# Extra TensorE matmuls ahead of four of the layer-input transposes, and an earlier weight split on VectorE in the attention phase

A Trainium2 kernel in raw Bass, reviewed for correctness before it was run.

## The reference

~~~python
import math
import jax, jax.numpy as jnp
from jax import lax
import numpy as np
D_MODEL = 1024
BATCH = 1
SEQ = 256
DEPTH = 2
MIX_WIDTH = D_MODEL
ATT_WIDTH = MIX_WIDTH // 2
FOURIER_WIDTH = MIX_WIDTH - ATT_WIDTH
N_HEADS = 8
HEAD_DIM = ATT_WIDTH // (2 * N_HEADS)
V_HEAD_DIM = 2 * HEAD_DIM
N_FGROUPS = 4
FGROUP_DIM = FOURIER_WIDTH // N_FGROUPS
IN_COLS = 3 * ATT_WIDTH + FOURIER_WIDTH
D_FF = ((8 * D_MODEL + 3 * 256 - 1) // (3 * 256)) * 256
Q_BLOCK = 128
LN_EPS = 1e-5
SUBLN_EPS = 1e-5
ALPHA = (2.0 * DEPTH) ** 0.25
BETA = (8.0 * DEPTH) ** -0.25
LAMBDA_STD = 0.1
def layer_norm(x, g, b):
    x32 = x.astype(jnp.float32)
    mu = jnp.mean(x32, axis=-1, keepdims=True)
    var = jnp.mean(jnp.square(x32 - mu), axis=-1, keepdims=True)
    return ((x32 - mu) * lax.rsqrt(var + LN_EPS) * g + b).astype(x.dtype)
def lambda_init_fn(layer_idx):
    return 0.8 - 0.6 * math.exp(-0.3 * layer_idx)
def diff_attention(q, k, v, lam, lam_init, subln_g):
    B, S = q.shape[0], q.shape[1]
    nb = S // Q_BLOCK
    slopes = jnp.exp2(-8.0 * jnp.arange(1, N_HEADS + 1, dtype=jnp.float32) / N_HEADS)
    kpos = jnp.arange(S, dtype=jnp.float32)
    scale = HEAD_DIM ** -0.5
    qb = q.reshape(B, nb, Q_BLOCK, N_HEADS, 2, HEAD_DIM).transpose(1, 0, 2, 3, 4, 5)
    starts = jnp.arange(nb, dtype=jnp.float32) * Q_BLOCK
    def block(args):
        qi, start = args
        s = jnp.einsum('bqhcd,bkhcd->bhcqk', qi, k).astype(jnp.float32) * scale
        qpos = start + jnp.arange(Q_BLOCK, dtype=jnp.float32)
        dist = jnp.abs(qpos[:, None] - kpos[None, :])
        s = s - slopes[:, None, None, None] * dist[None, None]
        p = jax.nn.softmax(s, axis=-1)
        a = p[:, :, 0] - lam * p[:, :, 1]
        o = jnp.einsum('bhqk,bkhd->bqhd', a.astype(v.dtype), v).astype(jnp.float32)
        o = o * lax.rsqrt(jnp.mean(jnp.square(o), axis=-1, keepdims=True) + SUBLN_EPS)
        o = o * subln_g * (1.0 - lam_init)
        return o.astype(v.dtype)
    out = lax.map(block, (qb, starts))
    return out.transpose(1, 0, 2, 3, 4).reshape(B, S, N_HEADS * V_HEAD_DIM)
def fourier_mix(u, w_f, b_f):
    B, S = u.shape[0], u.shape[1]
    ug = u.reshape(B, S, N_FGROUPS, FGROUP_DIM).astype(jnp.float32)
    f = jnp.fft.fft(ug, axis=3, norm='ortho')
    f = jnp.fft.fft(f, axis=1, norm='ortho').real.astype(u.dtype)
    y = jnp.einsum('bsgc,gcd->bsgd', f, w_f)
    return y.reshape(B, S, FOURIER_WIDTH) + b_f
def swiglu(h, w_gu, w_down):
    gu = jnp.einsum('bsd,df->bsf', h, w_gu)
    g, up = gu[..., :D_FF], gu[..., D_FF:]
    return jnp.einsum('bsf,fd->bsd', jax.nn.silu(g) * up, w_down)
def first_inputs(seed: int = 0) -> dict:
    key = jax.random.key(seed)
    ks = jax.random.split(key, 16)
    f32 = jnp.float32
    nrm = lambda k, shape: jax.random.normal(k, shape, f32)
    return {
        'x': nrm(ks[0], (BATCH, SEQ, D_MODEL)),
        'ln_in_g': 1.0 + 0.01 * nrm(ks[1], (D_MODEL,)),
        'ln_in_b': 0.01 * nrm(ks[2], (D_MODEL,)),
        'w_in': nrm(ks[3], (DEPTH, D_MODEL, IN_COLS)) * D_MODEL ** -0.5,
        'lam_params': LAMBDA_STD * nrm(ks[4], (DEPTH, 4, HEAD_DIM)),
        'subln_g': 1.0 + 0.01 * nrm(ks[5], (DEPTH, V_HEAD_DIM)),
        'w_f': nrm(ks[6], (DEPTH, N_FGROUPS, FGROUP_DIM, FGROUP_DIM)) * FGROUP_DIM ** -0.5,
        'b_f': 0.01 * nrm(ks[7], (DEPTH, FOURIER_WIDTH)),
        'w_o': nrm(ks[8], (DEPTH, MIX_WIDTH, D_MODEL)) * (MIX_WIDTH ** -0.5 * BETA),
        'ln1_g': 1.0 + 0.01 * nrm(ks[9], (DEPTH, D_MODEL)),
        'ln1_b': 0.01 * nrm(ks[10], (DEPTH, D_MODEL)),
        'w_gu': nrm(ks[11], (DEPTH, D_MODEL, 2 * D_FF)) * D_MODEL ** -0.5,
        'w_down': nrm(ks[12], (DEPTH, D_FF, D_MODEL)) * (D_FF ** -0.5 * BETA),
        'ln2_g': 1.0 + 0.01 * nrm(ks[13], (DEPTH, D_MODEL)),
        'ln2_b': 0.01 * nrm(ks[14], (DEPTH, D_MODEL)),
    }
def first_block(x, ln_in_g, ln_in_b, w_in, lam_params, subln_g, w_f, b_f, w_o,
              ln1_g, ln1_b, w_gu, w_down, ln2_g, ln2_b):
    B, S = x.shape[0], x.shape[1]
    h = layer_norm(x, ln_in_g, ln_in_b)
    for l in range(DEPTH):
        lam_init = lambda_init_fn(l)
        proj = jnp.einsum('bsd,de->bse', h, w_in[l])
        q = proj[..., :ATT_WIDTH].reshape(B, S, N_HEADS, 2, HEAD_DIM)
        k = proj[..., ATT_WIDTH:2 * ATT_WIDTH].reshape(B, S, N_HEADS, 2, HEAD_DIM)
        v = proj[..., 2 * ATT_WIDTH:3 * ATT_WIDTH].reshape(B, S, N_HEADS, V_HEAD_DIM)
        u = proj[..., 3 * ATT_WIDTH:]
        lp = lam_params[l].astype(jnp.float32)
        lam = jnp.exp(jnp.sum(lp[0] * lp[1])) - jnp.exp(jnp.sum(lp[2] * lp[3])) + lam_init
        a = diff_attention(q, k, v, lam, lam_init, subln_g[l])
        f = fourier_mix(u, w_f[l], b_f[l])
        mix = jnp.einsum('bse,ed->bsd', jnp.concatenate([a, f], axis=-1), w_o[l])
        h = layer_norm(ALPHA * h + mix, ln1_g[l], ln1_b[l])
        h = layer_norm(ALPHA * h + swiglu(h, w_gu[l], w_down[l]), ln2_g[l], ln2_b[l])
    return h
DEPTH_2 = 1
N_ATTN_HEADS = 8
HEAD_DIM_2 = 64
ATTN_WIDTH = N_ATTN_HEADS * HEAD_DIM_2
N_CONV_GROUPS = 8
CONV_GROUP_DIM = 64
CONV_WIDTH = N_CONV_GROUPS * CONV_GROUP_DIM
CONV_KSIZE = 3
D_FF_2 = 2816
N_SUBLAYERS = 3
N_MOD = 3
EPS = 1e-6
FFN_RES_WEIGHT = 0.5
MIX_IN_WIDTH = 3 * CONV_WIDTH + 3 * ATTN_WIDTH + 2 * D_MODEL
def rmsnorm(x, g):
    xf = x.astype(jnp.float32)
    inv = lax.rsqrt(jnp.mean(xf * xf, axis=-1, keepdims=True) + EPS)
    return (xf * inv).astype(x.dtype) * g
def modulate(x, shift, scale):
    return x * (1 + scale[:, None, :]) + shift[:, None, :]
def swiglu_2(x, w_gu, w_down):
    g, u = jnp.split(x @ w_gu, 2, axis=-1)
    return (jax.nn.silu(g) * u) @ w_down
def short_conv(b_gate, c_gate, xin, conv_w):
    v = c_gate * xin
    S = v.shape[1]
    vp = jnp.pad(v, ((0, 0), (CONV_KSIZE - 1, 0), (0, 0)))
    y = conv_w[0] * vp[:, 0:S, :]
    for k in range(1, CONV_KSIZE):
        y = y + conv_w[k] * vp[:, k:k + S, :]
    return b_gate * y
def stick_breaking_attention(q, k, v):
    S = q.shape[2]
    scale = HEAD_DIM_2 ** -0.5
    qf = q.astype(jnp.float32)
    kf = k.astype(jnp.float32)
    vf = v.astype(jnp.float32)
    outs = []
    for i in range(S // Q_BLOCK):
        start = i * Q_BLOCK
        end = start + Q_BLOCK
        q_blk = qf[:, :, start:end, :]
        k_c = kf[:, :, :end, :]
        v_c = vf[:, :, :end, :]
        z = jnp.einsum('bhqd,bhkd->bhqk', q_blk, k_c) * scale
        t_pos = start + jnp.arange(Q_BLOCK)
        s_pos = jnp.arange(end)
        valid = s_pos[None, :] < t_pos[:, None]
        sp = jnp.where(valid, jax.nn.softplus(z), 0.0)
        rem = lax.cumsum(sp, axis=3, reverse=True) - sp
        log_a = jax.nn.log_sigmoid(z) - rem
        a = jnp.where(valid, jnp.exp(log_a), 0.0)
        outs.append(jnp.einsum('bhqk,bhkd->bhqd', a, v_c))
    return jnp.concatenate(outs, axis=2).astype(q.dtype)
def mixer(u, w_mix_in, b_merge, conv_w, w_conv_out, w_attn_out, w_out):
    B, S, _ = u.shape
    proj = u @ w_mix_in
    idx = [CONV_WIDTH, 2 * CONV_WIDTH, 3 * CONV_WIDTH,
           3 * CONV_WIDTH + ATTN_WIDTH, 3 * CONV_WIDTH + 2 * ATTN_WIDTH,
           3 * CONV_WIDTH + 3 * ATTN_WIDTH, 3 * CONV_WIDTH + 3 * ATTN_WIDTH + D_MODEL]
    cb, cc, cx, q, k, v, ga, gb = jnp.split(proj, idx, axis=-1)
    ya = short_conv(cb, cc, cx, conv_w) @ w_conv_out
    def heads(t):
        return t.reshape(B, S, N_ATTN_HEADS, HEAD_DIM_2).transpose(0, 2, 1, 3)
    o = stick_breaking_attention(heads(q), heads(k), heads(v))
    o = o.transpose(0, 2, 1, 3).reshape(B, S, ATTN_WIDTH)
    yb = o @ w_attn_out
    merged = jax.nn.sigmoid(ga + b_merge[0]) * ya + jax.nn.sigmoid(gb + b_merge[1]) * yb
    return merged @ w_out
def second_inputs(seed: int = 0) -> dict:
    key = jax.random.key(seed)
    ks = jax.random.split(key, 24)
    f32 = jnp.float32
    L, D = DEPTH_2, D_MODEL
    def nrm(k, shape, s):
        return jax.random.normal(k, shape, f32) * s
    return {
        "x": nrm(ks[0], (BATCH, SEQ, D), 1.0),
        "c": nrm(ks[1], (BATCH, D), 1.0),
        "w_ada": nrm(ks[2], (L, D, N_SUBLAYERS * N_MOD * D), 0.5 * D ** -0.5),
        "b_ada": nrm(ks[3], (L, N_SUBLAYERS * N_MOD * D), 0.02),
        "norm1_g": 1.0 + nrm(ks[4], (L, D), 0.02),
        "ffn1_w_gu": nrm(ks[5], (L, D, 2 * D_FF_2), D ** -0.5),
        "ffn1_w_down": nrm(ks[6], (L, D_FF_2, D), D_FF_2 ** -0.5),
        "norm2_g": 1.0 + nrm(ks[7], (L, D), 0.02),
        "w_mix_in": nrm(ks[8], (L, D, MIX_IN_WIDTH), D ** -0.5),
        "b_merge": nrm(ks[9], (L, 2, D), 0.02),
        "conv_w": nrm(ks[10], (L, CONV_KSIZE, CONV_WIDTH), CONV_KSIZE ** -0.5),
        "w_conv_out": nrm(ks[11], (L, CONV_WIDTH, D), CONV_WIDTH ** -0.5),
        "w_attn_out": nrm(ks[12], (L, ATTN_WIDTH, D), ATTN_WIDTH ** -0.5),
        "w_out": nrm(ks[13], (L, D, D), D ** -0.5),
        "norm3_g": 1.0 + nrm(ks[14], (L, D), 0.02),
        "ffn2_w_gu": nrm(ks[15], (L, D, 2 * D_FF_2), D ** -0.5),
        "ffn2_w_down": nrm(ks[16], (L, D_FF_2, D), D_FF_2 ** -0.5),
        "final_g": 1.0 + nrm(ks[17], (D,), 0.02),
    }
def second_block(x, c, w_ada, b_ada, norm1_g, ffn1_w_gu, ffn1_w_down, norm2_g,
              w_mix_in, b_merge, conv_w, w_conv_out, w_attn_out, w_out,
              norm3_g, ffn2_w_gu, ffn2_w_down, final_g):
    B = x.shape[0]
    c_act = jax.nn.silu(c)
    h = x
    for l in range(DEPTH_2):
        mod = (c_act @ w_ada[l] + b_ada[l]).reshape(B, N_SUBLAYERS, N_MOD, D_MODEL)
        u = modulate(rmsnorm(h, norm1_g[l]), mod[:, 0, 0], mod[:, 0, 1])
        h = h + FFN_RES_WEIGHT * mod[:, 0, 2][:, None, :] * swiglu_2(u, ffn1_w_gu[l], ffn1_w_down[l])
        u = modulate(rmsnorm(h, norm2_g[l]), mod[:, 1, 0], mod[:, 1, 1])
        y = mixer(u, w_mix_in[l], b_merge[l], conv_w[l], w_conv_out[l], w_attn_out[l], w_out[l])
        h = h + mod[:, 1, 2][:, None, :] * y
        u = modulate(rmsnorm(h, norm3_g[l]), mod[:, 2, 0], mod[:, 2, 1])
        h = h + FFN_RES_WEIGHT * mod[:, 2, 2][:, None, :] * swiglu_2(u, ffn2_w_gu[l], ffn2_w_down[l])
    return rmsnorm(h, final_g)
def setup_inputs(seed=0):
    out = dict(first_inputs(seed))
    for name, value in second_inputs(seed + 1).items():
        if name != "x":
            out[name + "_2"] = value
    return out
def reference(
    x, ln_in_g, ln_in_b, w_in, lam_params, subln_g, w_f, b_f, w_o, ln1_g, ln1_b, w_gu, w_down,
    ln2_g, ln2_b, c_2, w_ada_2, b_ada_2, norm1_g_2, ffn1_w_gu_2, ffn1_w_down_2, norm2_g_2,
    w_mix_in_2, b_merge_2, conv_w_2, w_conv_out_2, w_attn_out_2, w_out_2, norm3_g_2,
    ffn2_w_gu_2, ffn2_w_down_2, final_g_2,
):
    x = first_block(
        x, ln_in_g, ln_in_b, w_in, lam_params, subln_g, w_f, b_f, w_o, ln1_g, ln1_b, w_gu,
        w_down, ln2_g, ln2_b,
    )
    return second_block(
        x, c_2, w_ada_2, b_ada_2, norm1_g_2, ffn1_w_gu_2, ffn1_w_down_2, norm2_g_2, w_mix_in_2,
        b_merge_2, conv_w_2, w_conv_out_2, w_attn_out_2, w_out_2, norm3_g_2, ffn2_w_gu_2,
        ffn2_w_down_2, final_g_2,
    )
_drawn_inputs = setup_inputs
def setup_inputs(seed=0):
    import zlib
    import numpy as np
    out = dict(_drawn_inputs(seed))
    spreads = {}
    factors = {'ln_in_g': 4.515,
     'ln_in_b': 3.253,
     'lam_params': 4.548,
     'subln_g': 8.0,
     'b_f': 8.0,
     'ln1_g': 3.511,
     'ln1_b': 3.409,
     'ln2_g': 3.604,
     'ln2_b': 3.498,
     'norm1_g_2': 8.0,
     'norm2_g_2': 7.262,
     'b_merge_2': 8.0,
     'norm3_g_2': 64.0,
     'final_g_2': 7.961,
     'w_attn_out_2': 3.144}
    for name, (base, spread) in spreads.items():
        noise = np.random.default_rng([zlib.crc32(name.encode()), seed]).standard_normal(out[name].shape)
        drawn = base * np.exp(spread * noise) if base else spread * noise
        out[name] = __import__('jax').numpy.asarray(drawn.astype(out[name].dtype))
    for name, factor in factors.items():
        out[name] = (out[name] * factor).astype(out[name].dtype)
    return out
~~~

## The kernel before

This version passed the check below.

Parts that the change does not touch are left out, as marked.

~~~python
import math
from contextlib import ExitStack
import numpy as np
import concourse.bass as bass
from concourse import mybir
F32 = mybir.dt.float32
F32R = mybir.dt.float32r
ALU = mybir.AluOpType
ACT = mybir.ActivationFunctionType
AX_X = mybir.AxisListType.X
P = 128
S = 256
D = 1024
KT = D // P
DEPTH = 2
HEADS = 8
ATT = 512
HD = 32
VD = 64
GROUPS = 4
FF = 2816
FT = FF // (2 * P)
SLOTS = 3
CH = 2048
LAYER_CHUNKS = 8 + 4 + 3 * FT
MIX_CHUNKS = 20 + 2 + 2 + 4
N_CHUNKS = DEPTH * LAYER_CHUNKS + 2 * 3 * FT + MIX_CHUNKS
ADA_COLS = 384
ADA_TILES = 9 * D // ADA_COLS
ADA_STEPS = FT - 3
MODS = 3 * KT
SHIFT_SCALE = 2 * KT
HALF = 512
ALPHA = (2.0 * DEPTH) ** 0.25
LN_EPS = 1e-5
SUBLN_EPS = 1e-5
RMS_EPS = 1e-6
LN1_G, LN1_B, LN2_G, LN2_B, B_F, SUBLN, ONE_MINUS_LI, LAM_INIT, LAM_ROWS = 0, 8, 16, 24, 32, 36, 37, 38, 39
LAYER_COLS = LAM_ROWS + 4 * HD
LNI_G, LNI_B, C_COL, B_ADA, NORM_G, B_MERGE, CONV_W = 0, 8, 16, 24, 96, 120, 136
COMMON_COLS = CONV_W + 12
IDENT, TRI, ONES, MASK, DFT_S, DFT_C, DIST, Q_SCALE = 0, 128, 256, 384, 768, 1280, 1536, 2048
CONST_COLS = Q_SCALE + 4
LN_ROWS, GATE_ROWS, FINAL_ROW = 0, 10, 13
WORK = 10888
COS = S // 2 + 1
HUGE = 3.0e38
V0, V1, U0, U1, Q0, K0, Q1, K1, O0, G0 = 0, 1, 2, 3, 4, 5, 6, 7, 8, 12
def fused_blocks(nc, x, stream, ada, w_f, layer_params, common_params, rows, consts32, out):
    with ExitStack() as ctx:
        def sb(name, shape, dt=F32):
            return ctx.enter_context(nc.sbuf_tensor(name, shape, dt))
        def sem(name):
            return ctx.enter_context(nc.semaphore(name))
# ... lines 55 to 61 left out
        x_full = sb("x_full", [P, 4, S])
        x_hi = sb("x_hi", [P, KT, S], F32R)
        x_lo = sb("x_lo", [P, KT, S], F32R)
        mix_hi = sb("mix_hi", [P, KT, S], F32R)
# ... lines 66 to 68 left out
        tables = sb("tables", [P, 3, GROUPS * P])
        ones_r = sb("ones_r", [P, P], F32R)
        lp = [sb(f"lp{l}", [P, LAYER_COLS]) for l in range(DEPTH)]
        cp = sb("cp", [P, COMMON_COLS])
# ... lines 73 to 136 left out
        B = [ctx.enter_context(nc.psum_tensor(f"bank{i}", [P, 512], F32)) for i in range(8)]
        RES = B[4:8]
        SCORES = B[4:8]
        XT = B[2:6]
# ... lines 141 to 243 left out
        MIX_T = (DEPTH * LAYER_CHUNKS + 3 * FT) // SLOTS
        FFN1_T = DEPTH * LAYER_CHUNKS // SLOTS
        assert LAYER_CHUNKS % SLOTS == 0 and (3 * FT) % SLOTS == 0
        LT = LAYER_CHUNKS // SLOTS
# ... lines 248 to 271 left out
        def _(pool):
# ... lines 273 to 298 left out
                    nc.gpsimd.tensor_tensor(head_rstd[:, f, :], head_var[:, f, :], neg_half, ALU.pow)\
                        .then_inc(head_rstd_ready, 1)
            def ada_tiles(f):
                first = ADA_STEPS * f
                pool.dma_start(ada_raw, ada[first]).then_inc(ada_landed, 16)
                with pool.Fori(first + 1, first + ADA_STEPS) as a:
                    pool.wait_ge(ada_step, KT * a)
                    pool.dma_start(ada_raw, ada[bass.ds(a, 1)].rearrange("a p k n -> (a p) k n"))\
                        .then_inc(ada_landed, 16)
            nc.gpsimd.memset(neg_half, -0.5).then_inc(neg_half_ready, 1)
            nc.gpsimd.memset(ones_r[:, :].bitcast(F32), 1.0).then_inc(ones_ready, 1)
            pool.dma_start(cp[:, :], common_params).then_inc(common_landed, 16)
            pool.wait_ge(neg_half_ready, 1)
            inverse_root(0)
            pool.wait_ge(raw_landed[1], 16)
            load_gain_rows(0)
            for i in range(3):
                pool.dma_start(gate_rows[:, i, :], rows[GATE_ROWS + i:GATE_ROWS + i + 1, :].broadcast_to([P, D]))\
                    .then_inc(gate_rows_landed, 16)
            for l in range(DEPTH):
                residual_stream(2 * l)
                load_gain_rows(2 * l + 1)
                head_roots(l)
                inverse_root(2 * l + 1)
                residual_stream(2 * l + 1)
                load_gain_rows(2 * l + 2)
                ada_tiles(l)
                inverse_root(2 * l + 2)
            inverse_root(5)
            pool.wait_ge(h_ready, 4 * (2 * DEPTH) + 4)
            pool.dma_start(gain_rows[:, 0, :], rows[FINAL_ROW:FINAL_ROW + 1, :].broadcast_to([P, D]))\
                .then_inc(final_row_landed, 16)
            ada_tiles(2)
            for n in (6, 7, 8):
                inverse_root(n)
        @block.tensor
        def _(pe):
            def passes(out, wh, wl, xh, xl, natural, start, stop):
                if natural:
                    pairs = ((xh, wh), (xh, wl), (xl, wh))
                else:
                    pairs = ((wh, xh), (wh, xl), (wl, xh))
                for i, (stationary, moving) in enumerate(pairs):
                    last = nc.tensor.matmul(out, stationary, moving, start=start and i == 0,
                                            stop=stop and i == 2, skip_group_check=True)
                return last
            def projection(t, j, bank, xh, xl, ks=range(KT), order=tuple(range(KT)), natural=False, before=None):
                if ks[0] == 0:
                    pe.wait_ge(lo_ready, 3 * t + (j + 1))
                wh, wl = chunk(w_hi, j % SLOTS, KT), chunk(w_lo, j % SLOTS, KT)
                for i in ks:
                    k = order[i]
                    if before is not None:
                        before(k)
                    for n in range(2):
                        cols = slice(n * P, (n + 1) * P)
                        if natural:
                            last = passes(bank[:, n * S:(n + 1) * S], wh[:, k, :], wl[:, k, :], xh[:, k, cols],
                                          xl[:, k, cols], True, i == 0 and n == 0, i == KT - 1)
                        else:
                            last = passes(bank[:, n * S:(n + 1) * S], wh[:, k, cols], wl[:, k, cols], xh[:, k, :],
                                          xl[:, k, :], False, i == 0 and n == 0, i == KT - 1)
                if ks[-1] == KT - 1:
                    last.then_inc(chunk_done, 1)
            def token_projection(t, j, banks, c, before):
                pe.wait_ge(lo_ready, 3 * t + (j + 1))
                wh, wl = chunk(w_hi, j % SLOTS, 4), chunk(w_lo, j % SLOTS, 4)
                for i in range(4):
                    k = 4 * c + i
                    before(k)
                    for m in range(2):
                        cols = slice(m * P, (m + 1) * P)
                        last = passes(banks[m][:, :], wh[:, i, :], wl[:, i, :], x_hi[:, k, cols], x_lo[:, k, cols],
                                      True, k == 0, k == KT - 1)
                last.then_inc(chunk_done, 1)
            def to_residual(t, j, xh, xl, tiles, first, last_chunk, before=lambda k: None, rows=range(2)):
                pe.wait_ge(lo_ready, 3 * t + (j + 1))
                wh, wl = chunk(w_hi, j % SLOTS, 2), chunk(w_lo, j % SLOTS, 2)
                def product(i, b, start, stop):
                    m, cols = b // 2, slice(b % 2 * HALF, (b % 2 + 1) * HALF)
                    tokens = slice(m * P, (m + 1) * P)
                    k = tiles[i]
                    return passes(RES[b][:, :], wh[:, i, cols], wl[:, i, cols], xh[:, k, tokens], xl[:, k, tokens],
                                  True, start, stop)
                if last_chunk:
                    for i in range(2):
                        before(tiles[i])
                    for b in range(4):
                        for i in range(2):
                            last = product(i, b, False, i == 1)
                        last.then_inc(res_bank if b < 3 else chunk_done, 1)
                    return
                for i in rows:
                    before(tiles[i])
                    for b in range(4):
                        last = product(i, b, first and i == 0, False)
                if rows[-1] == 1:
                    last.then_inc(chunk_done, 1)
            def input_tile(n):
                return lambda k: pe.wait_ge(x_ready, 8 * back(n) + (k + 1))
            def transposes(n):
                for b in range(4):
                    m, c = b // 2, b % 2
                    pe.wait_ge(z_ready, 4 * n + b + 1)
                    for k in range(4 * c, 4 * c + 4):
                        last = nc.tensor.transpose(XT[k // 2][:, k % 2 * S + m * P:k % 2 * S + (m + 1) * P],
                                                   z[:, m, k * P:(k + 1) * P], ident)
                        if m == 1 and k % 2 == 1:
                            last.then_inc(transposed, 1)
            def ffn_down(t, j, step, first=False, last_step=False):
                pe.wait_ge(hid_ready, step + 1)
                hh, hl = (hid_hi2, hid_lo2) if last_step else (hid_hi, hid_lo)
                to_residual(t, j, hh, hl, (0, 1), first, last_step)
            def ffn(t, j, f, n_in, with_ada):
                def gate_up(t, j, i):
                    pe.wait_ge(silu_done, FT * f + i)
                    projection(t, j, B[0], x_hi, x_lo)
                    pe.wait_ge(hidden_ready, FT * f + i)
                    projection(t, j + 1, B[1], x_hi, x_lo)
                projection(t, j, B[0], x_hi, x_lo, before=input_tile(n_in))
                projection(t, j + 1, B[1], x_hi, x_lo)
                gate_up(t, j + 2, 1)
                ffn_down(t, j + 4, FT * f, first=True)
                with pe.Fori(0, FT - 3) as i:
                    gate_up(t + i, j + 5, i + 2)
                    ffn_down(t + i, j + 7, FT * f + i + 1)
                gate_up(t + (FT - 3), j + 5, FT - 1)
                ffn_down(t + (FT - 3), j + 7, FT * f + (FT - 2))
                if with_ada:
                    sum_gates(f)
                ffn_down(t, j + 3 * FT - 1, FT * f + (FT - 1), last_step=True)
                if with_ada:
                    sum_shifts(f)
            def sum_gates(f):
                pe.wait_ge(ones_ready, 1)
                pe.wait_ge(acc_ready, f + 1)
                pe.wait_ge(silu_done, FT * f + FT)
                for c, bank in ((0, B[3]), (1, B[0])):
                    for i, part in enumerate((mix_hi, mix_lo)):
                        last = nc.tensor.matmul(bank[:, :], ones_r[:, :],
                                                part[:, 2 * c:2 * c + 2, :].rearrange("p k n -> p (k n)"),
                                                start=i == 0, stop=i == 1)
                last.then_inc(gates_reduced, 1)
            def sum_shifts(f):
                for q in range(SHIFT_SCALE):
                    last = nc.tensor.matmul(B[1][:, q:q + 1], ada_acc[:, q * P:(q + 1) * P], ones[:, 0:1],
                                            start=True, stop=True, skip_group_check=True)
                last.then_inc(shifts_reduced, 1)
            pe.wait_ge(ident_landed, 16)
            for l in range(DEPTH):
                t = LT * l
                def scores(p):
                    for m in range(2):
                        for u in range(4):
                            if p >= 1 and m == 0:
                                pe.wait_ge(biased, 16 * l + 4 * (p - 1) + u + 1)
                            r = HD * u
                            last = nc.tensor.matmul(SCORES[u][:, m * S:(m + 1) * S],
                                                    qT[r:r + HD, p, m * P:(m + 1) * P], kT[r:r + HD, p, :],
                                                    start=True, stop=True, skip_group_check=True)
                            if m == 1:
                                last.then_inc(scores_done, 1)
                def transpose_a(h):
                    bank = B[3] if h < 4 else B[0]
                    if h >= 1:
                        pe.wait_ge(aT_ready, 8 * l + h)
                    for m in range(2):
                        pe.wait_ge(a_ready, 16 * l + (2 * h + m + 1))
                        for kk in range(2):
                            last = nc.tensor.transpose(bank[:, kk * S + m * P:kk * S + (m + 1) * P],
                                                       probs[:, h % 3, 0, m, kk * P:(kk + 1) * P], ident)
                    last.then_inc(aT_done, 1)
                def values(h):
                    pe.wait_ge(aT_ready, 8 * l + (h + 1))
                    bank = B[2 + h // 4]
                    for m in range(2):
                        at = m * S + h % 4 * VD
                        for kk in range(2):
                            last = nc.tensor.matmul(bank[:, at:at + VD], aT_s[:, h % 2, kk, m * P:(m + 1) * P],
                                                    v_s[:, kk, h * VD:(h + 1) * VD], start=kk == 0, stop=kk == 1,
                                                    skip_group_check=True)
                    last.then_inc(o_done, 1)
                def fourier_tables():
                    pe.wait_ge(consts_landed, 16)
                    pe.wait_ge(wf_landed, 16 * DEPTH)
                    for c, part in ((0, cos_c), (1, neg_sin_c)):
                        nc.tensor.matmul(B[6 + c][:, :], part, wf[l][:, :, :].rearrange("p g n -> p (g n)"),
                                         start=True, stop=True).then_inc(tables_done, 1)
                def fourier_tokens(g):
                    if g >= 1:
                        pe.wait_ge(mix_f_ready, 4 * l + g)
                    for m in range(2):
                        last = nc.tensor.matmul(B[1][:, 0:S], u_s[:, m, g * P:(g + 1) * P], dft_s[:, m, :],
                                                start=m == 0, stop=m == 1)
                    last.then_inc(P_done, 1)
                def fourier_features(g):
                    pe.wait_ge(P_ready, 4 * l + (g + 1))
                    cos, sin, minus_sin = (tables[:, c, g * P:(g + 1) * P] for c in range(3))
                    nc.tensor.matmul(B[1][:, 0:COS], cos, P_s[:, 0:COS], start=True, stop=False,
                                     skip_group_check=True)
                    nc.tensor.matmul(B[1][:, COS:S], cos, P_s[:, COS - 2:0:-1], start=False, stop=False,
                                     skip_group_check=True)
                    nc.tensor.matmul(B[1][:, 1:COS - 1], sin, P_s[:, COS:S], start=False, stop=True,
                                     skip_group_check=True)
                    nc.tensor.matmul(B[1][:, COS:S], minus_sin, P_s[:, S - 1:COS - 1:-1], start=False, stop=True,
                                     skip_group_check=True).then_inc(y_done, 1)
                def transpose_o(f):
                    pe.wait_ge(on_ready, 2 * l + (f + 1))
                    for e in range(2):
                        for m in range(2):
                            last = nc.tensor.transpose(B[2 + f][:, e * S + m * P:e * S + (m + 1) * P],
                                                       on_s[:, f, m, e * P:(e + 1) * P], ident)
                    last.then_inc(onT_done, 1)
# ... lines 512 to 527 left out
                pe.wait_ge(proj_evac, 8 * l + 2)
                projection(t, Q0, B[0], x_hi, x_lo)
                projection(t, K0, B[1], x_hi, x_lo)
                pe.wait_ge(proj_evac, 8 * l + 5)
                projection(t, Q1, B[0], x_hi, x_lo, ks=range(0, 2))
                pe.wait_ge(proj_evac, 8 * l + 6)
                pe.wait_ge(tables_kept, 3 * l + 3)
                scores(0)
                projection(t, Q1, B[0], x_hi, x_lo, ks=range(2, 6))
                scores(1)
                transpose_a(0)
                projection(t, Q1, B[0], x_hi, x_lo, ks=range(6, 8))
                values(0)
                fourier_tokens(0)
                transpose_a(1)
                pe.wait_ge(proj_evac, 8 * l + 7)
                projection(t, K1, B[0], x_hi, x_lo, ks=range(0, 2))
                values(1)
                transpose_a(2)
                projection(t, K1, B[0], x_hi, x_lo, ks=range(2, 4))
                values(2)
                fourier_features(0)
                transpose_a(3)
                projection(t, K1, B[0], x_hi, x_lo, ks=range(4, 6))
                values(3)
                projection(t, K1, B[0], x_hi, x_lo, ks=range(6, 8))
                fourier_tokens(1)
                pe.wait_ge(proj_evac, 8 * l + 8)
# ... lines 556 to 587 left out
            EV = 8 * DEPTH
            def z_scores(h):
# ... lines 590 to 593 left out
                bank = B[2 + h % 2]
                nc.tensor.matmul(bank[:, 0:S], k[:, 0:P], q, start=True, stop=True, skip_group_check=True)
                nc.tensor.matmul(bank[:, S:S + P], k[:, P:S], q[:, P:S], start=False, stop=True,
                                 skip_group_check=True).then_inc(z_done, 1)
            def remainders(h):
                pe.wait_ge(masked_ready, h + 1)
                if h >= 2:
                    pe.wait_ge(log_a_ready, h - 1)
                bank, sp_ = B[4 + h % 2], soft[h % 3]
                nc.tensor.matmul(bank[:, 0:S], tri, sp_[:, 0:S], start=True, stop=False, skip_group_check=True)
                nc.tensor.matmul(bank[:, P:S], ones, sp_[:, S:S + P], start=False, stop=True, skip_group_check=True)
                nc.tensor.matmul(bank[:, S:S + P], tri, sp_[:, S:S + P], start=False, stop=True,
                                 skip_group_check=True).then_inc(rem_done, 1)
            def values2(h):
                pe.wait_ge(a2_ready, h + 1)
# ... lines 609 to 611 left out
                out = B[6 + h // 2 % 2][r:r + VD, :]
                nc.tensor.matmul(out[:, 0:S], v_s[:, 0, h * VD:(h + 1) * VD], log_a[:, h % 4, 0:S], start=True,
                                 stop=False, skip_group_check=True)
                nc.tensor.matmul(out[:, P:S], v_s[:, 1, h * VD:(h + 1) * VD], log_a[:, h % 4, S:S + P], start=False,
                                 stop=True, skip_group_check=True).then_inc(o2_done, 1)
            pe.wait_ge(ada_kept, 3)
            for c in range(2):
                token_projection(t, c, B[0:2], c, input_tile(6))
            for j in range(2, 20):
# ... lines 621 to 626 left out
                if j < 6 or j >= 13:
                    projection(t, j, B[j % 2], x_hi, x_lo)
                    continue
                for part in range(2):
                    h = 2 * (j - 6) + part
                    projection(t, j, B[j % 2], x_hi, x_lo, ks=range(4 * part, 4 * part + 4))
                    if h == 0:
                        pe.wait_ge(proj_evac, EV + 6)
# ... lines 635 to 659 left out
            for i in range(4):
                to_residual(t, 24 + i, x_hi, x_lo, (2 * i, 2 * i + 1), i == 0, i == 3,
                            lambda k: pe.wait_ge(merged_ready, k // 2 + 1))
            transposes(7)
            ffn(MIX_T, MIX_CHUNKS, 3, 7, False)
        @block.scalar
        def _(act):
# ... lines 667 to 924 left out
            for j in range(22, 24):
                if j == 22:
                    split(t, j + 3)
                for q in range(2):
                    p = 2 * (j - 22) + q
                    act.wait_ge(merged_done, p + 1)
                    nc.scalar.activation(x_hi[:, 2 * p:2 * p + 2, :], branch[:, 2 * p:2 * p + 2, :], ACT.Copy)\
                        .then_inc(merged_hi, 1)
                if j == 23:
# ... lines 934 to 943 left out
        def _(dve):
# ... lines 945 to 1002 left out
            def input_split(n):
                for k in range(KT):
                    at = 8 * back(n) + k + 1
                    dve.wait_ge(x_full_ready, at)
                    nc.vector.tensor_copy(x_hi[:, k, :], x_full[:, k % 4, :]).then_inc(x_hi_ready, 1)
                    dve.wait_ge(x_hi_ready, at)
                    nc.vector.tensor_tensor(x_lo[:, k, :], x_full[:, k % 4, :], x_hi[:, k, :].bitcast(F32),
                                            ALU.subtract).then_inc(x_ready, 1)
            def keep_shifts(f):
# ... lines 1012 to 1072 left out
                    nc.vector.tensor_tensor(mix_lo[:, 0:4, :].rearrange("p k n -> p (k n)"),
                                            ada_acc[:, SHIFT_SCALE * P:],
                                            mix_hi[:, 0:4, :].rearrange("p k n -> p (k n)").bitcast(F32),
                                            ALU.subtract).then_inc(acc_ready, 1)
                after_up(t, j + 5, FT * f + (FT - 1))
                hidden_lo(FT * f + (FT - 1), hid_hi2, hid_lo2)
                if not final:
                    split(t, j + 9)
                if with_ada:
                    keep_gates(f)
            for b in range(4):
                dve.wait_ge(x_landed[b], 16)
                layer_stats(0, b)
            dve.wait_ge(common_landed, 16)
            dve.wait_ge(c_act_ready, 1)
            for l in range(DEPTH):
                t = LT * l
                layer_scaled(2 * l)
                if l == 0:
                    split(0, 0)
                else:
                    keep_shifts(l - 1)
                input_split(2 * l)
                split(t, 1)
                split(t, 2)
                split(t, 3)
                dve.wait_ge(params_landed, 16 * DEPTH)
                lam_rows = lp[l][:, LAM_ROWS:LAM_ROWS + 4 * HD]
                nc.vector.tensor_tensor(lam_prod, lam_rows[:, 0:2 * HD], lam_rows[:, 2 * HD:4 * HD], ALU.mult)\
                    .then_inc(lam_step, 1)
                dve.wait_ge(lam_step, 2 * l + 1)
                nc.vector.reduce_sum(lam_sum, lam_prod.rearrange("p (a n) -> p a n", a=2), AX_X)\
                    .then_inc(lam_step, 1)
                nc.vector.tensor_scalar(subg, lp[l][:, SUBLN:SUBLN + 1], lp[l][:, ONE_MINUS_LI:ONE_MINUS_LI + 1],
                                        math.sqrt(VD), ALU.mult, ALU.mult)
                def add_bias(h):
                    for c in range(2):
                        u = 2 * (h % 2) + c
                        dve.wait_ge(scores_done, 16 * l + 2 * h + c + 1)
                        if h >= 3:
                            dve.wait_ge(aT_done, 8 * l + (h - 2))
                        for m in range(2):
                            last = nc.vector.tensor_tensor_reduce(
                                out=probs[:, h % 3, c, m, :], in0=SCORES[u][:, m * S:(m + 1) * S], in1=dist[:, m, :],
                                scale=2.0 ** -(h + 1), scalar=HUGE, op0=ALU.add, op1=ALU.min,
                                accum_out=neg_max[:, h % 3, c, m:m + 1])
                        last.then_inc(biased, 1)
                def combine(h):
                    dve.wait_ge(probs_ready, 16 * l + 2 * h + 2)
                    nc.vector.reciprocal(inv_sums, sums[:, h, 1, :]).then_inc(inv_ready, 1)
                    dve.wait_ge(inv_ready, 8 * l + h + 1)
                    nc.vector.scalar_tensor_tensor(ratios, sums[:, h, 0, :], neg_lam, inv_sums, ALU.mult, ALU.mult)\
                        .then_inc(ratios_ready, 1)
                    dve.wait_ge(ratios_ready, 8 * l + h + 1)
                    for m in range(2):
                        nc.vector.scalar_tensor_tensor(probs[:, h % 3, 0, m, :], probs[:, h % 3, 1, m, :],
                                                       ratios[:, m:m + 1], probs[:, h % 3, 0, m, :], ALU.mult,
                                                       ALU.add).then_inc(a_ready, 1)
                def mix_fourier(g):
                    dve.wait_ge(mix_f_hi, 4 * l + (g + 1))
                    nc.vector.scalar_tensor_tensor(mix_lo[:, 4 + g, :], B[1][:, 0:S], lp[l][:, B_F + g:B_F + g + 1],
                                                   mix_hi[:, 4 + g, :].bitcast(F32), ALU.add, ALU.subtract)\
                        .then_inc(mix_f_ready, 1)
                def head_variance(f):
                    at = 4 * l + 2 * f
                    s0 = sums[:, 4 * f:4 * f + 4, 0, :].rearrange("p h m -> p m h")
                    eps = head_eps[:, f, :].rearrange("p (m h) -> p m h", m=2)
                    nc.vector.scalar_tensor_tensor(eps, s0, VD * SUBLN_EPS, s0, ALU.mult, ALU.mult)\
                        .then_inc(head_step, 1)
                    dve.wait_ge(osq_done, 2 * l + f + 1)
                    nc.vector.reduce_sum(head_ms[:, f, :], on_s[:, f, :, :].rearrange("p m (h n) -> p (m h) n", n=VD),
                                         AX_X).then_inc(head_step, 1)
                    dve.wait_ge(head_step, at + 2)
                    nc.vector.tensor_tensor(head_var[:, f, :], head_ms[:, f, :], head_eps[:, f, :], ALU.add)\
                        .then_inc(head_var_ready, 1)
                def head_scaled(f):
                    dve.wait_ge(head_rstd_ready, 2 * l + f + 1)
                    nc.vector.tensor_tensor(on_s[:, f, :, :].rearrange("p m (h n) -> p (m h) n", n=VD),
                                            B[2 + f][:, :].rearrange("p (a n) -> p a n", n=VD),
                                            head_rstd[:, f, :].unsqueeze(2).broadcast_to([P, 8, VD]), ALU.mult)\
                        .then_inc(on_ready, 1)
                def mix_attention(f):
                    dve.wait_ge(mix_a_hi, 2 * l + (f + 1))
                    nc.vector.scalar_tensor_tensor(mix_lo[:, 2 * f:2 * f + 2, :],
                                                   B[2 + f][:, :].rearrange("p (e n) -> p e n", e=2), subg,
                                                   mix_hi[:, 2 * f:2 * f + 2, :].bitcast(F32), ALU.mult,
                                                   ALU.subtract).then_inc(mix_a_ready, 1)
                dve.wait_ge(lam_exp_ready, l + 1)
                nc.vector.tensor_scalar(neg_lam, lam_exp[:, 1:2], lam_exp[:, 0:1], lp[l][:, LAM_INIT:LAM_INIT + 1],
                                        ALU.subtract, ALU.subtract).then_inc(neg_lam_ready, 1)
                for j in range(4, 8):
                    split(t, j)
                dve.wait_ge(neg_lam_ready, l + 1)
                add_bias(0)
                add_bias(1)
                combine(0)
                add_bias(2)
                combine(1)
                add_bias(3)
                combine(2)
                combine(3)
                split(t, 8)
                mix_fourier(0)
                head_variance(0)
                split(t, 9)
                head_scaled(0)
                add_bias(4)
                add_bias(5)
                combine(4)
                mix_fourier(1)
                add_bias(6)
                combine(5)
                add_bias(7)
                mix_attention(0)
                combine(6)
                mix_fourier(2)
                combine(7)
                mix_fourier(3)
                head_variance(1)
                head_scaled(1)
                split(t, 10)
                split(t, 11)
                split(t, 12)
                mix_attention(1)
                layer_residual(2 * l + 1, LAYER_CHUNKS * l + O0 + 4)
                layer_scaled(2 * l + 1)
                input_split(2 * l + 1)
                split(t, 13)
                split(t, 14)
                ffn(t, G0, l, True)
                layer_residual(2 * l + 2, LAYER_CHUNKS * (l + 1))
            layer_scaled(4)
            dve.wait_ge(gain_rows_landed, 32 * 4 + 32)
            for b in range(4):
                dve.wait_ge(z_ready, 4 * 4 + b + 1)
                nc.vector.tensor_tensor(tile_of(h, b), tile_of(z, b), gain_rows[:, 0, b % 2 * HALF:(b % 2 + 1) * HALF],
                                        ALU.mult).then_inc(h_scaled, 1)
            for b in range(4):
                dve.wait_ge(h_scaled, 4 * 4 + b + 1)
                nc.vector.tensor_tensor(tile_of(h, b), tile_of(h, b), gain_rows[:, 1, b % 2 * HALF:(b % 2 + 1) * HALF],
                                        ALU.add).then_inc(h_ready, 1)
            sum_of_squares(5, 0)
            rms_scaled(5)
            keep_shifts(1)
            input_split(5)
            split(FFN1_T, 1)
            split(FFN1_T, 2)
            ffn(FFN1_T, 0, 2, True)
            gated_residual(6, 3 * MIX_T)
            rms_scaled(6)
            keep_shifts(2)
            input_split(6)
            split(MIX_T, 1)
            t = MIX_T
            split(t, 2)
            dve.wait_ge(consts_landed, 16)
            nc.vector.memset(vpad[:, :, 0:2], 0.0).then_inc(pads_ready, 1)
            for j in range(6):
                split(t, j + 3)
            def softplus(h):
                dve.wait_ge(soft_step, 3 * h + 3)
                if h >= 3:
                    dve.wait_ge(rem_done, h - 2)
                z, small_log = B[2 + h % 2][:, 0:384], remain[:, h % 2, :]
                nc.vector.scalar_tensor_tensor(soft[h % 3], z, 0.0, small_log, ALU.max, ALU.add)\
                    .then_inc(soft_raw, 1)
                if h >= 4:
                    dve.wait_ge(o2_done, h - 3)
                nc.vector.scalar_tensor_tensor(log_a[:, h % 4, :], z, 0.0, small_log, ALU.min, ALU.subtract)\
                    .then_inc(z_read, 1)
                dve.wait_ge(soft_raw, h + 1)
                nc.vector.tensor_tensor(soft[h % 3], soft[h % 3], mask, ALU.mult)\
                    .then_inc(masked_ready, 1)
            def subtract_remainder(h):
                dve.wait_ge(rem_done, h + 1)
                dve.wait_ge(z_read, h + 1)
                nc.vector.tensor_tensor(log_a[:, h % 4, :], log_a[:, h % 4, :], B[4 + h % 2][:, 0:384],
                                        ALU.subtract).then_inc(log_a_ready, 1)
            def mask_a(h):
                dve.wait_ge(a_exp_ready, h + 1)
                nc.vector.tensor_tensor(log_a[:, h % 4, :], log_a[:, h % 4, :], mask, ALU.mult).then_inc(a2_ready, 1)
            def heads_lo(p):
                dve.wait_ge(o2_hi, p + 1)
                nc.vector.tensor_tensor(mix_lo[:, p, :], B[6 + p % 2][:, 0:S], mix_hi[:, p, :].bitcast(F32),
                                        ALU.subtract).then_inc(o2_ready, 1)
            def conv(i):
                dve.wait_ge(chunk_done, 3 * t + 11 + i)
                dve.wait_ge(proj_evac, 8 * DEPTH + 10)
                nc.vector.tensor_tensor(vpad[:, 2 * i:2 * i + 2, 2:S + 2],
                                        B[i][:, :].rearrange("p (m n) -> p m n", m=2), gate_c[:, 2 * i:2 * i + 2, :],
                                        ALU.mult).then_inc(cx_evac, 1)
                dve.wait_ge(cx_evac, i + 1)
                dve.wait_ge(pads_ready, 1)
                for n in (2 * i, 2 * i + 1):
                    y = conv_y[:, n, :]
                    tap = [cp[:, CONV_W + 4 * w + n:CONV_W + 4 * w + n + 1] for w in range(3)]
                    nc.vector.tensor_scalar(y, vpad[:, n, 0:S], tap[0], None, ALU.mult).then_inc(conv_step, 1)
                    for w in (1, 2):
                        dve.wait_ge(conv_step, 4 * n + w)
                        nc.vector.scalar_tensor_tensor(y, vpad[:, n, w:w + S], tap[w], y, ALU.mult, ALU.add)\
                            .then_inc(conv_step, 1)
                    dve.wait_ge(conv_step, 4 * n + 3)
# ... lines 1275 to 1309 left out
            for j, banks in ((22, B[6:8]), (23, B[0:2])):
# ... lines 1311 to 1324 left out
                for q in range(2):
# ... lines 1326 to 1328 left out
                    nc.vector.tensor_tensor(x_lo[:, 2 * p:2 * p + 2, :], branch[:, 2 * p:2 * p + 2, :],
                                            x_hi[:, 2 * p:2 * p + 2, :].bitcast(F32), ALU.subtract)\
                        .then_inc(merged_ready, 1)
                if j == 23:
# ... lines 1333 to 1387 left out
def kernel(**inputs):
# ... lines 1389 to 1440 left out
    ins = [nc.dram_tensor(k, v.shape, mybir.dt.from_np(v.dtype), kind="ExternalInput").ap() for k, v in arrays.items()]
    out = nc.dram_tensor("out", (S, D), F32, kind="ExternalOutput").ap()
# ... lines 1443 to 1446 left out
~~~

## The change

While the residual is being normalised, TensorE has nothing to do and its clock can fall back. The change gives it eleven throwaway matmuls into bank 0 before the transposes of norms 1, 3, 6 and 7, so that the projections that follow start at full rate. It also moves the low-part split of weight chunk 8 ahead of `combine(3)`.

~~~diff
--- before.py
+++ after.py
@@ -395,9 +395,15 @@
                 if rows[-1] == 1:
                     last.then_inc(chunk_done, 1)
             def input_tile(n):
                 return lambda k: pe.wait_ge(x_ready, 8 * back(n) + (k + 1))
+            def turn_over(count):
+                for _ in range(count):
+                    nc.tensor.matmul(B[0][:, :], ones_r[:, :], x_hi[:, 0:2, :].rearrange("p k n -> p (k n)"),
+                                     start=True, stop=True, skip_group_check=True)
             def transposes(n):
+                if n in (1, 3, 6, 7):
+                    turn_over(11)
                 for b in range(4):
                     m, c = b // 2, b % 2
                     pe.wait_ge(z_ready, 4 * n + b + 1)
                     for k in range(4 * c, 4 * c + 4):
@@ -1169,10 +1175,10 @@
                 add_bias(2)
                 combine(1)
                 add_bias(3)
                 combine(2)
+                split(t, 8)
                 combine(3)
-                split(t, 8)
                 mix_fourier(0)
                 head_variance(0)
                 split(t, 9)
                 head_scaled(0)
~~~

## The check

The check is the build for the chip, then a run in the instruction-level simulator with its race detector on. The run must end, and the outputs must be finite and agree with the reference within bounds. The ways it can end:

A. it passes
B. a data race: two accesses to the same memory (SBUF, PSUM or DRAM) that nothing orders, a PSUM bank conflict among them
C. a semaphore race: a wait that different increments can meet, or an increment or clear that is not ordered with a wait and can change what the wait sees
D. deadlock or hang: instructions wait on each other for ever, whether the build finds the cycle, the simulator stops, or the run times out
E. NaN or inf turns up in an output or on the way
F. wrong values: finite, but they differ from the reference by more than the check allows
G. a read of memory that was never written or still holds another tile's data, or an access out of bounds
H. the build refuses the kernel: no space, an operand or instruction that the hardware rules do not allow, or a check of the builder such as low-precision accumulation
I. the chip stops the program with an error

## The review, before the run

The new matmuls sit before the `pe.wait_ge(z_ready, 4 * n + b + 1)` in `transposes`, so that wait does not protect them. Whatever they touch must already be ordered by earlier waits on TensorE. They read `ones_r` and `x_hi[:, 0:2, :]` and write all of `B[0]`.

**x_hi.** Before n = 1, 3 and 6 it was written by `input_split`, and TensorE has waited on `x_ready` for it. Before n = 7 it was written by the ScalarE copies that increment `merged_hi`. TensorE has waited for `merged_ready` up to 4 in the last `to_residual` chunks. The next writer, `input_split(n)`, depends on transposes issued after the new matmuls. Safe.

**ones_r.** GpSimd fills it, and only `sum_gates` waits on `ones_ready`. The first turn-over, at n = 1, comes earlier than that. The order still holds indirectly. The memset precedes `inverse_root(0)` on the in-order GpSimd queue, its result feeds norm 0, and TensorE waits on that norm's `z_ready`. `subg` relies on the same kind of order on VectorE and already passes. An explicit wait would be better, but this is probably sound.

**B[0] at n = 1 and 3.** The last use is `transpose_a(7)`. `values(7)` waits for `aT_ready` at 8l + 8, so the bank has been read out. The K1 projection was evacuated earlier (`proj_evac, 8 * l + 8`). Safe.

**B[0] at n = 7.** Chunk 23 of the mixer uses `B[0:2]`. Those results go through `branch`, `merged_done`, `merged_hi` and `merged_ready`, and TensorE waits for the last of these. Safe.

**B[0] at n = 6.** This transpose follows `ffn(..., 2, 5, True)`, the FFN that carries the third group of ada tiles. `sum_gates(2)` writes the gate halves with `for c, bank in ((0, B[3]), (1, B[0]))` and increments `gates_reduced`.

- TensorE then runs the last `ffn_down`, which waits on `lo_ready` and on `hid_ready` at 33 for step 32.
- `sum_shifts(2)` follows and has no wait.
- `transposes(6)` then begins with eleven writes to `B[0]`.

On VectorE the order at the end of that FFN is `hidden_lo`, `split(t, j + 9)`, `keep_gates(f)`. The `hid_ready` that TensorE saw comes from `hidden_lo`, before `keep_gates(2)` reads the gate banks. The `lo_ready` it needs is for the last chunk of this FFN, not for the split just ahead of `keep_gates`. No visible wait puts `keep_gates(2)` before the turn-over.

The old code was covered. The transposes write only `B[2:6]`, after a `z_ready` that follows `keep_gates` on VectorE. The next write of `B[0]` was behind `pe.wait_ge(ada_kept, 3)`, just before `token_projection`. The turn-over at n = 6 moves a write of `B[0]` ahead of both. TensorE may well arrive later in time, after 24 residual matmuls and 16 small ones, but nothing enforces that. If it arrives early, half the gates become column sums of `x_hi`. The Trainium skill's page "PSUM — Partial Sum Buffer" also makes a TensorE write against a VectorE read of one bank and quadrant a collision. The body of `keep_gates` is hidden, but some engine must read `B[0]` after `gates_reduced`.

**split(t, 8).** Chunk 8 reuses slot 2, last held by chunk 5 (K0), whose matmuls are issued before `scores(0)`. The slot does not depend on `combine(3)`. The residual risk is the hidden ScalarE order. If ScalarE made the high part of chunk 8 only after copying head 3's transposed probabilities, VectorE would wait on itself through ScalarE and TensorE.

**Shapes, dtypes and numerics.** A [128,128] stationary and a 512-column moving operand, both F32R, fill one bank, as in `sum_gates`. `start=True` clears only `B[0]`, and the next projection starts its own group. No semaphore count changes. The products are never meant to be read.

The least trusted place is the write of `B[0]` in `turn_over` at n = 6, against `keep_gates(2)`.

Chances: A 0.15, B 0.71, C 0.01, D 0.08, E 0.005, F 0.03, G 0.005, H 0.01, I 0.00.

Forecast: B

## The result

The version failed with a data race.

~~~text
PsumBankConflict: PSUM bank conflict (core 0): PE WRITE(bank0) and the earlier DVE READ(bank0) both use PSUM bank 0, partitions 0-31, and nothing orders them: the earlier instruction is DVE instruction #793 and engine PE is only synchronized with DVE instructions through #790. Two engines may not access one 2048-byte PSUM bank within the same 32-partition quadrant at the same time, reads included and whether or not their bytes overlap (here partitions 0-127 on DVE and 0-127 on PE): the bank is one single-ported RAM per partition and the hardware does not arbitrate. On trn2 the NEFF runs to completion and NRT reports TRAINIUM_NC_ERROR_TYPE_PSUM_COLLISION (NRT_EXEC_COMPLETED_WITH_ERR, code 1004), a colliding read can return corrupted data and a colliding Activation or DVE write is mostly dropped; measured for every pairing of a PE write, an Activation read or write and a DVE read or write in one block, clean across quadrants and across banks. Order the two with a semaphore wait, or put them on different banks. (neuron-cc's scheduler fences such pairs, in a pass concourse does not run; Tile serializes the accesses to each PSUM bank.)
Prior Instruction I-7389 : DVE TensorTensor out=[dt.float32@gate_rows_set+2560:[[3072, 128], [1, 512]]] in=[dt.float32@bank0_set:[[512, 128], [1, 512]], dt.float32@gate_rows_set+2560:[[3072, 128], [1, 512]]] op=AluOpType.add  update:S[gates_kept]++1
Current Instruction I-3293 :  PE Matmult out=[dt.float32@bank0_set:[[512, 128], [1, 512]]] in=[dt.float32r@x_hi_set:[[2048, 128], [1, 512]], dt.float32r@ones_r_set:[[128, 128], [1, 128]]] start_tensor_calc=True stop_tensor_calc=True tile_size=(128, 128) tile_position=(0, 0) 
~~~

## The repair

A later version passed the same check. Against the failing version:

~~~diff
--- before.py
+++ after.py
@@ -392,22 +392,22 @@
                     before(tiles[i])
                     for b in range(4):
                         last = product(i, b, first and i == 0, False)
                 if rows[-1] == 1:
                     last.then_inc(chunk_done, 1)
             def input_tile(n):
                 return lambda k: pe.wait_ge(x_ready, 8 * back(n) + (k + 1))
             def turn_over(count):
                 for _ in range(count):
-                    nc.tensor.matmul(B[0][:, :], ones_r[:, :], x_hi[:, 0:2, :].rearrange("p k n -> p (k n)"),
+                    nc.tensor.matmul(B[2][:, :], ones_r[:, :], x_hi[:, 0:2, :].rearrange("p k n -> p (k n)"),
                                      start=True, stop=True, skip_group_check=True)
             def transposes(n):
-                if n in (1, 3, 6, 7):
+                if n in (1, 3, 7):
                     turn_over(11)
                 for b in range(4):
                     m, c = b // 2, b % 2
                     pe.wait_ge(z_ready, 4 * n + b + 1)
                     for k in range(4 * c, 4 * c + 4):
                         last = nc.tensor.transpose(XT[k // 2][:, k % 2 * S + m * P:k % 2 * S + (m + 1) * P],
                                                    z[:, m, k * P:(k + 1) * P], ident)
                         if m == 1 and k % 2 == 1:
                             last.then_inc(transposed, 1)
~~~

## Why

The fault is the bank that `turn_over` writes, together with its position in `transposes`. The added code runs `turn_over(11)` for `n in (1, 3, 6, 7)`. Each of its matmuls writes the whole of bank 0 through `nc.tensor.matmul(B[0][:, :], ones_r[:, :], ...)`. The call stands before `pe.wait_ge(z_ready, 4 * n + b + 1)`, so that wait orders none of these writes.

The message identifies the place. The earlier instruction reads bank 0 and adds it into `gate_rows_set+2560`. A partition of that tensor holds 3072 elements, which is three rows of 1024, and 2560 = 2 * 1024 + 512. It is therefore the second half of gate row 2. `sum_gates` puts the second half (`c` = 1) into `B[0]`, and row 2 belongs to `ffn(FFN1_T, 0, 2, True)`. The next transposes after that FFN are those of n = 6. They are the only ones in the list that directly follow an FFN with gates: the other two gate-producing FFNs are followed by norms 2 and 4, and the next `input_split` calls after them are those of n = 2 and n = 5, none of which is in the list.

Events at the end of that FFN, in code order on TensorE:
1. `sum_gates(2)` fills `B[3]` and `B[0]` and increments `gates_reduced`.
2. The last `ffn_down` waits for `hid_ready` at 2 * 11 + 10 + 1 = 33 and for its own chunk's `lo_ready`.
3. `sum_shifts(2)` waits for nothing.
4. `turn_over(11)` writes `B[0]`.

On VectorE, `hidden_lo` comes first, then `split(t, j + 9)`, then `keep_gates(f)`. TensorE's last waits are met before `keep_gates`. The message says the same in numbers: the read is DVE instruction #793, and PE is synchronized only through #790. It fits that #790 is the end of `hidden_lo`, followed by the split and the first gate half. The numbering is not printed against the code, so this mapping is a reading.

The version before the change had no such hole. Its transposes write only `XT = B[2:6]`, after `z_ready`. Its next write of `B[0]` stands behind `pe.wait_ge(ada_kept, 3)`.

The repair has two edits. Removing 6 from the list takes away the reported write altogether, which is a cure: no throwaway matmul runs between `sum_gates(2)` and the reader any more. Moving the target from `B[0]` to `B[2]` keeps the throwaway writes away from the bank in which `sum_gates` leaves half of its result. `B[2]` is also a bank that the following transposes overwrite anyway.

Either edit alone might have been enough for this message. With 6 kept and `B[2]` as target, the gate banks `B[3]` and `B[0]` are not touched. With 6 dropped and `B[0]` kept, n = 1, 3 and 7 remain. Neither single edit was run. In the failing run, n = 1 and n = 3 come before the report in code order and were not themselves reported. Whether `B[0]` at n = 7 was clean is not shown.

The move of `split(t, 8)` ahead of `combine(3)` has no part in the fault. The repair leaves it as it is, and the repaired version passed.

The evidence does not show the hidden body of `keep_gates`.

## On a chip

Yes, if TensorE reaches the extra matmuls before VectorE has read bank 0: the tool message and the Trainium skill's "PSUM — Partial Sum Buffer" page say a TensorE write against a VectorE read of one bank and quadrant is not arbitrated, can corrupt the read, and ends the run with status 1004. Even without such a collision, a gate half read late would hold sums of `x_hi`. The 24 residual matmuls and 16 small ones in between may usually give VectorE enough time, but no line of the code guarantees it, and no chip run is shown.

## The review in hindsight

The review was right in both letter and place. The deciding step was to check each n separately and, at n = 6, list what TensorE had last waited for: "The `hid_ready` that TensorE saw comes from `hidden_lo`, before `keep_gates(2)` reads the gate banks." It paired that with the two waits the old code relied on, `z_ready` and `pe.wait_ge(ada_kept, 3)`, and showed that the new write comes ahead of both. The message's #793 against #790 states the same gap.

It inferred the reader, whose body is left out, from `gates_reduced` and the banks in `sum_gates`. It also did not let the likely timing, 24 plus 16 matmuls in between, stand in for an order. The passes it gave to n = 1 and n = 3 agree with the run, which reported nothing there. Its pass for `B[0]` at n = 7 remains untested, because the repair moved to another bank. The doubt about `split(t, 8)` was closed by the passing repair, which keeps that move.

## What to carry to other kernels

Throwaway work that nobody reads still writes a bank, and that write needs the same ordering against the bank's last reader as any real result. When an instruction is put ahead of an existing wait, list per call site what the engine has already waited for, and check whether the last reader of the target bank lies before that point in its own engine's order. A run of matmuls in between is time, not order. PSUM ordering is per bank and quadrant, so check at each call site that the scratch bank has no pending read or write by another engine and no open accumulation group.
